# Two-block transformer forward pass with modulated attention, MLP and four attention branches

A Trainium2 kernel in Tile, and a series of changes to it. Each change is traced through the code, then its result is given.

The kernel streams its weight matrices as items: `issue` loads each on the `nc.sync` queue into a raw tile, and for "w" items `prep` splits each half into an F32R high part `wh` and a remainder `wl`. `use_item` sums three products per weight tile in PSUM banks of tag "acc", which ScalarE or VectorE then empty. Side work such as normalisations, transposes and attention is written as generators in the queues `hp`, `lp` and `cq`, and each `tick` between matmul groups advances them. Block one uses the pool `b1`; after `b1_stack.close()`, block two uses `b2` and later `b3`. Slot counts per tag, data dependencies between tiles and the order in which the code emits work on each engine order everything.

## The inputs

The reference program's inputs, by name, type and shape:

~~~text
x: float32 [1, 256, 2048]
c: float32 [1, 2048]
ctx: float32 [1, 256, 2048]
c_ctx: float32 [2048]
norm_attn_w: float32 [1, 2048]
norm_mlp_w: float32 [1, 2048]
w_ada: float32 [1, 2048, 12288]
b_ada: float32 [1, 12288]
w_in: float32 [1, 2048, 2560]
attn_sink: float32 [1, 16]
pool_w: float32 [1, 4, 256, 256]
pool_scale: float32 [1, 1024]
w_out: float32 [1, 2048, 2048]
w_mlp_up: float32 [1, 2048, 8192]
w_mlp_down: float32 [1, 8192, 2048]
final_norm_w: float32 [2048]
norm_w_2: float32 [1, 2048]
w_in_2: float32 [1, 2048, 17492]
fox_b_f_2: float32 [1, 4]
diff_lq1_2: float32 [1, 64]
diff_lk1_2: float32 [1, 64]
diff_lq2_2: float32 [1, 64]
diff_lk2_2: float32 [1, 64]
diff_subln_w_2: float32 [1, 128]
w_branch_2: float32 [1, 4, 512, 2048]
w_out_2: float32 [1, 2048, 2048]
rel_bias_2: float32 [32, 12]
final_norm_w_2: float32 [2048]
~~~

## The kernel

This version passes the check below. Parts that the changes do not touch are left out, as marked.

~~~python
from collections import deque
from contextlib import ExitStack
import concourse.bass as bass
import concourse.tile as tile
from concourse import mybir
from concourse._compat import with_exitstack
FP32 = mybir.dt.float32
F32R = mybir.dt.float32r
AF = mybir.ActivationFunctionType
OP = mybir.AluOpType
AX = mybir.AxisListType
PSUM = bass.MemoryType.PSUM
DRAM = bass.MemoryType.DRAM
D = 2048
T = 256
EPS = 1e-6
NEG = -1e30
LOWEST = -3e38
TAKEN = -3.4e38
RAW, RAW_EXTRA = 3, 2
CTX_AT = "u0"
FILL, ADA_IN, ADA_POOL, ADA_REST = 4, 10, 4, 1
LP1, LAG, LAGK = 1.1, 3, 2
RATES = (1.2, 1.2, 1.2, 1.0)
# ... lines 25 to 28 left out
def two_blocks_kernel(ctx: ExitStack, tc: tile.TileContext, I, out: bass.AP):
    nc = tc.nc
    ctx.enter_context(tc.manual_schedule())
    V, S, G, PE = nc.vector, nc.scalar, nc.gpsimd, nc.tensor
    const = ctx.enter_context(tc.tile_pool(name="const", bufs=1))
    raw_p = ctx.enter_context(tc.tile_pool(name="raw", bufs=RAW))
    w_p = ctx.enter_context(tc.tile_pool(name="w", bufs=5))
    xr = ctx.enter_context(tc.tile_pool(name="xr", bufs=8))
    nat = ctx.enter_context(tc.tile_pool(name="nat", bufs=1))
    dram = ctx.enter_context(tc.tile_pool(name="scratch", bufs=1, space=DRAM))
    ps_p = ctx.enter_context(tc.tile_pool(name="ps", bufs=1, space=PSUM))
    banks = {"acc": 4, "ada": 1, "b": 3}
    def bank(shape, name="bk", tag="b"):
        return ps_p.tile(shape, FP32, tag=tag, name=name, bufs=banks[tag])
    def xtile(tag, dt=F32R, shape=(128, 4, 256)):
        return xr.tile(list(shape), dt, tag=tag, name="x" + tag)
    def act(out_, in_, func=AF.Copy, **kw):
        S.activation(out=out_, in_=in_, func=func, **kw)
    def sub_lo(lo, full, hi):
        V.tensor_tensor(out=lo, in0=full, in1=hi.bitcast(FP32), op=OP.subtract)
    def bc(ap, shape):
        return ap.to_broadcast(shape)
    hp, lp, cq = deque(), deque(), deque()
    ctx_on = [False]
    def step(q):
        while q:
            try:
                next(q[0])
                return True
            except StopIteration:
                q.popleft()
        return False
    lp_rate, due = [1.0], [0.0]
    def beside(w):
        due[0] += w
        while due[0] >= 1:
            due[0] -= 1
            step(lp)
    def tick():
        if not step(hp) and ctx_on[0]:
            step(cq)
        beside(lp_rate[0])
    def drain(q):
        while step(q):
            pass
    items, raws, units = [], {}, []
    state = dict(issued=0, up=0, uw=0, hold=None)
    AHEAD = 3
    extra = dict(pool=None, until=0, live=0, main=0)
    from_extra, with_issue = set(), {}
    w_units, wtiles = [], {}
    accs = {}
    after_item, g_part = {}, []
    def add_w(name, parts, kt, n):
        i = len(items)
        items.append(("w", parts, kt, n))
        for h in range(2):
            units.append((i, h))
            w_units.append((i, h))
        return i
    def add_direct(kind, key, k, src):
        i = len(items)
        items.append((kind, key, k, src))
        units.append((i, 0))
        return i
    def issue():
        i = state["issued"]
        if i >= len(items):
            return
        if i < extra["until"] and extra["live"] < RAW_EXTRA:
            extra["live"] += 1
            from_extra.add(i)
            r = extra["pool"].tile([128, 2048], FP32, tag="raw", name="raw", bufs=RAW_EXTRA)
        elif extra["main"] < RAW:
            extra["main"] += 1
            r = raw_p.tile([128, 2048], FP32, tag="raw", name="raw")
        else:
            return
        state["issued"] += 1
        it = items[i]
        if i in with_issue:
            with_issue.pop(i)()
        if it[0] == "w":
            _, parts, kt, n = it
            v = r[:, 0:kt * n].rearrange("p (k n) -> p k n", k=kt)
            for src, c0, c1 in parts:
                nc.sync.dma_start(v[:, :, c0:c1], src.rearrange("(k p) n -> p k n", p=128))
            raws[i] = v
        elif it[0] == "ak":
            raws[i] = r[:, 0:4 * it[3].shape[1]].rearrange("p (k n) -> p k n", k=4)
            nc.sync.dma_start(raws[i], it[3].rearrange("(k p) n -> p k n", p=128))
        else:
            raws[i] = r.rearrange("p (k n) -> p k n", k=4)
            nc.sync.dma_start(r, it[3])
    def prep():
        if state["up"] >= len(units):
            return
        i, h = units[state["up"]]
        state["up"] += 1
        it = items[i]
        while i not in raws:
            issue()
        r = raws[i]
        if it[0] == "w":
            _, parts, kt, n = it
            kh = kt // 2
            wh = w_p.tile([128, kh, n], F32R, tag="wh", name="wh")
            wl = w_p.tile([128, kh, n], F32R, tag="wl", name="wl")
            src = r[:, h * kh:(h + 1) * kh, :]
            act(wh, src)
            sub_lo(wl, src, wh)
            wtiles[i, h] = (wh, wl)
            state["uw"] += 1
            done = h == 1
        elif it[0] == "av":
            _, key, k, _ = it
            rf = r.rearrange("p k n -> p (k n)")
            c = cst[:, k, 0:1]
            if not g_part:
                g_part.append(extra["pool"].tile([128, 2048], FP32, tag="raw", name="g_part", bufs=RAW_EXTRA))
                V.tensor_scalar(g_part[0], rf, c, None, op0=OP.mult)
            else:
                for h_ in range(2):
                    s_ = slice(1024 * h_, 1024 * h_ + 1024)
                    V.scalar_tensor_tensor(out=g_part[0][:, s_], in0=rf[:, s_], scalar=c, in1=g_part[0][:, s_],
                                           op0=OP.mult, op1=OP.add)
            done = True
        else:
            kind, key, k, _ = it
            n_k = 4 if kind == "ak" else FILL if key == ("g", 5) else 16
            n = r.shape[2]
            if k == 0:
                accs[key] = bank([128, n], "adab", "ada")
            for j in range(4):
                PE.matmul(out=accs[key][32 * j:32 * j + 32, :], lhsT=cst[:, 4 * k + j if kind == "ak" else k, :],
                          rhs=r[:, j, :], start=k == 0, stop=k == n_k - 1)
            if k == n_k - 1:
                rows = b1.tile([128, 512], FP32, tag="rows", name="rows", bufs=2)[:, 0:n]
                act(rows, accs.pop(key))
                after_item[key[0]](rows, *key[1:])
            done = True
        if done:
            raws.pop(i)
            extra["live" if i in from_extra else "main"] -= 1
            issue()
    w_used = [0]
    def next_kind():
        return items[units[state["up"]][0]][0] if state["up"] < len(units) else None
    def ahead(n=AHEAD):
        while n and state["uw"] < min(w_used[0] + AHEAD, len(w_units)) and not (
                state["hold"] is not None and state["up"] >= state["hold"] and next_kind() != "w"):
            prep()
            n -= 1
    def take(i, h, n=AHEAD):
        w_used[0] += 1
        while (i, h) not in wtiles:
            prep()
        ahead(n)
        return wtiles.pop((i, h))
    def mm3(acc, xs, wh, wl, first, last):
        hi, lo = xs
        PE.matmul(out=acc, lhsT=hi, rhs=wh, start=first, stop=False)
        PE.matmul(out=acc, lhsT=hi, rhs=wl, start=False, stop=False)
        PE.matmul(out=acc, lhsT=lo, rhs=wh, start=False, stop=last)
    def use_item(i, k0, klast, pairs, ticks=True):
        kt = items[i][2]
        kh = kt // 2
        for h in range(2):
            wh, wl = take(i, h)
            for j in range(kh):
                k = k0 + h * kh + j
                for acc, lhs in pairs:
                    mm3(acc, lhs(k), wh[:, j], wl[:, j], k == 0, k == klast)
            if ticks:
                tick()
    def new_acc(n=512):
        return bank([128, n], "acc", "acc")
    def block(idx, lhs, n=512):
        a = [new_acc(n) for _ in range(2)]
        pairs = [(a[t], (lambda k, t=t: lhs(k, t))) for t in range(2)]
        k = 0
        total = sum(items[i][2] for i in idx)
        for i in idx:
            use_item(i, k, total - 1, pairs)
            k += items[i][2]
        return a
    def pair(order, lhs, before=None):
        acc = [[new_acc() for _ in range(2)] for _ in range(2)]
        n = max(g for _, g, _ in order)
        for e, g, i in order:
            if before:
                before(g)
            use_item(i, 4 * g, 4 * n + 3, [(acc[e][t], (lambda k, t=t: lhs(k, t))) for t in range(2)])
        return acc
    def lhs_of(hi, lo):
        def f(k, t):
            s = slice(t * 128, (t + 1) * 128)
            return hi[k // 4][:, k % 4, s], lo[k // 4][:, k % 4, s]
        return f
    def w_block(w, r0, c0, kts=16, n=512):
        return [add_w("w", [(w[r0 + 512 * g:r0 + 512 * (g + 1), c0:c0 + n], 0, n)], 4, n) for g in range(kts // 4)]
    w_ada, w_in, w_out = I["w_ada"][0], I["w_in"][0], I["w_out"][0]
# ... lines 231 to 233 left out
    COLS = {"q0": 0, "q1": 512, "kv": 1024, "u0": 1536, "u1": 2048}
    win_blk = {}
    GROUPS = ((0, 2), (2, 2), (4, 4), (8, 4), (12, 4))
    LAST = len(GROUPS) - 1
    def ada_k(chunk, g, k):
        k0, n = GROUPS[g]
        c = chunk * D + k0 * 128
        add_direct("ak", ("col", chunk, g), k, w_ada[512 * k:512 * (k + 1), c:c + n * 128])
# ... lines 242 to 245 left out
    def ada_n(n):
        for _ in range(n):
            if ada_q:
                add_direct(KINDS.pop(0) if KINDS else "an", *ada_q.popleft())
# ... lines 250 to 253 left out
    IN_ORDER = (("q0", "q1", "u0", "u1", "kv"),) * LAST + (("kv", "u0", "u1", "q0", "q1"),)
# ... lines 255 to 264 left out
    def add_wo(n, g):
        wo_blk[n, g] = add_w("w", [(w_out[512 * g:512 * (g + 1), 512 * n:512 * n + 512], 0, 512)], 4, 512)
    for n in range(4):
        for g in (2, 3):
# ... lines 269 to 275 left out
    assert not ada_q
    up_blk, down_blk, fill_unit = {}, {}, []
    for k in range(16):
        ada_q.append((("g", 5), k, w_ada[128 * k:128 * (k + 1), 5 * D:6 * D]))
    KINDS.extend(["an"] * FILL + ["av"] * (16 - FILL))
    def wtile(w, r, c):
        return add_w("w", [(w[r:r + 512, c:c + 512], 0, 512)], 4, 512)
    LATE = tuple((e, g) for gs in ((0, 1, 2), (3,)) for e in (0, 1) for g in gs)
    BOTH = tuple((e, g) for g in range(4) for e in (0, 1))
    count = [0]
    for c in range(4):
        for n in range(4):
            up_blk[c, n] = []
            for e, g in BOTH if c + n == 0 else [] if c == 0 and n == 1 else [(0, g) for g in range(4)]:
                up_blk[c, n].append((e, g, wtile(w_up, 512 * g, c * 2048 + (n + e) * 512)))
                if c:
                    count[0] += 1
# ... lines 293 to 296 left out
        for n in range(4):
            down_blk[c, n] = [wtile(w_down, c * 2048 + 512 * g, n * 512) for g in range(4)]
    assert not ada_q
    def pair_w(w, r0, c0, c1, order):
        return [(e, g, wtile(w, r0 + 512 * g, (c0, c1)[e])) for e, g in order]
    in2 = {}
    for nm, c0, nb in (("dsa", DSA0, 3), ("sm", 0, 0), ("idx", IDXQ0, 2), ("fox", FOX0, 3), ("diff", DIFF0, 3),
                       ("dil", DIL0, 3), ("z", Z0, 4)):
        if nm == "sm":
            in2["sm"] = [add_w("w", [(w_in2[:, IDXK0:IDXK0 + 80], 0, 80), (w_in2[:, FOXF0:FOXF0 + 4], 80, 84)], 16, 84)]
        else:
            if nm == "dsa":
                in2["dsa", 0] = pair_w(w_in2, 0, c0, c0 + 512, LATE)
            for j in range(2 if nm == "dsa" else 0, nb):
                in2[nm, j] = w_block(w_in2, 0, c0 + 512 * j)
    br_blk = {}
    for n in range(4):
        for b in range(4):
            in2["gate", b, n] = w_block(w_in2, 0, GATE0 + b * D + n * 512)
            br_blk[b, n] = [add_w("w", [(w_br[b, :, n * 512:(n + 1) * 512], 0, 512)], 4, 512)]
    wo2_blk = [pair_w(w_out2, 0, 0, 512, LATE), *(w_block(w_out2, 0, 512 * n) for n in (2, 3))]
    ident = const.tile([128, 128], FP32, name="ident")
    nc.sync.dma_start(ident, I["ident"])
    b1_stack = ctx.enter_context(ExitStack())
    b1 = b1_stack.enter_context(tc.tile_pool(name="b1", bufs=2, reuse_waits="tile"))
    def rows_of(dst, r0, nm, n):
        a = I[nm]
        S.dma_start(dst[r0:r0 + n, :], bass.AP(tensor=a.tensor, offset=a.offset, ap=[[128, n], [1, 128]]))
    crows = b1.tile([32, 128], FP32, name="crows", bufs=1)
    rows_of(crows, 0, "c", 16)
    rows_of(crows, 16, "c_ctx", 16)
    extra.update(pool=b1, until=up_blk[1, 0][0][2])
    for _ in range(2):
        issue()
    xn = nat.tile([128, 2, D], FP32, tag="n1", name="xn")
    cn = nat.tile([128, 2, D], FP32, tag="n2", name="cn")
    def load_x(t):
        def f():
            nc.sync.dma_start(xn[:, t], I["x"][0, t * 128:(t + 1) * 128, :])
        return f
    def load_ctx(t):
        def f():
            nc.sync.dma_start(cn[:, t], I["ctx"][0, t * 128:(t + 1) * 128, :])
        return f
    c1 = b1.tile([128, C1_N], FP32, name="c1", bufs=1)
    vrows = b1.tile([72, 128], FP32, name="vrows", bufs=1)
    brows = b1.tile([96, 128], FP32, name="brows", bufs=1)
    rows_of(brows, 0, "b_ada", 96)
    S.dma_start(c1, I["c1"])
    for r0, nm, n in ((0, "norm_attn_w", 16), (16, "norm_mlp_w", 16), (32, "final_norm_w", 16), (48, "norm_w_2", 16),
                      (64, "pool_scale", 8)):
        rows_of(vrows, r0, nm, n)
    with_issue[2] = load_x(0)
    with_issue[3] = load_x(1)
    with_issue[win_blk["q1", 0]] = load_ctx(0)
    with_issue[win_blk["u0", 0]] = load_ctx(1)
    for _ in range(RAW + RAW_EXTRA - 2):
        issue()
    sink = b1.tile([128, 8, 2, 2], FP32, name="sink", bufs=1)
    a = I["attn_sink"]
    sink1 = b1.tile([128, 16], FP32, name="sink1", bufs=1)
    G.dma_start(sink1, bass.AP(tensor=a.tensor, offset=a.offset, ap=[[0, 128], [1, 16]]))
    gb = {}
    def gate_bias(chunk):
        gb[chunk] = b1.tile([128, 512], FP32, tag="gb", name="gb", bufs=1)
        G.memset(gb[chunk], 0.0)
        a = I["b_ada"]
        for n in range(4):
            G.dma_start(gb[chunk][32 * n:32 * n + 1, :], bass.AP(tensor=a.tensor, offset=a.offset + chunk * D + n * 512,
                                                                 ap=[[512, 1], [1, 512]]))
    ones = const.tile([128, 128], FP32, name="ones")
    G.memset(ones, 1.0)
    half_neg = const.tile([128, 8], FP32, name="half_neg")
    G.memset(half_neg, -0.5)
    warm = b1.tile([128, 1], FP32, name="warm", bufs=1)
# ... lines 372 to 374 left out
    sg = b1.tile([128, 32], FP32, name="sg", bufs=1)
    act(sg, bk, AF.Sigmoid)
    cst = b1.tile([128, 16, 32], FP32, name="cst", bufs=1)
# ... lines 378 to 380 left out
    vt = const.tile([128, 72], FP32, name="vt")
    bt = const.tile([128, 96], FP32, name="bt")
    naw, nmw, fnw, nw2, psc = (vt[:, a:b] for a, b in ((0, 16), (16, 32), (32, 48), (48, 64), (64, 72)))
    fnw2c = const.tile([128, 16], FP32, name="fnw2c")
    def vectors():
        bk = bank([128, 4, 128])
        PE.transpose(bk[:, 0, 0:72], vrows, ident[0:72, 0:72])
        PE.transpose(bk[:, 1, 0:96], brows, ident[0:96, 0:96])
        V.tensor_copy(out=vt, in_=bk[:, 0, 0:72])
        V.tensor_copy(out=bt, in_=bk[:, 1, 0:96])
        V.tensor_tensor(out=fnw2c, in0=fnw, in1=nw2, op=OP.mult)
    gate_bias(2)
    identr = b1.tile([128, 128], F32R, name="identr", bufs=1)
    V.tensor_copy(out=identr, in_=ident)
    maskr = b1.tile([128, 2, 128], F32R, name="maskr", bufs=1)
    mask = b1.tile([128, 2, 128], FP32, tag="p", name="mask")
    G.dma_start(mask, I["mask"])
    V.tensor_copy(out=maskr, in_=mask)
    sink8 = b1.tile([128, 8, 2, 2], FP32, name="sink8", bufs=1)
    V.tensor_copy(out=sink, in_=bc(sink1.rearrange("p (a e) -> p a e", e=2)[:, :, None, :], [128, 8, 2, 2]))
    V.tensor_scalar(sink8, sink, 8.0, None, op0=OP.mult)
    def rstd_of(ss, n, name, width=D):
        r = const.tile([128, n], FP32, tag="rstd", name=name, bufs=6)
        V.tensor_scalar(r, ss, 1.0 / width, EPS, op0=OP.mult, op1=OP.add)
        G.tensor_tensor(out=r, in0=r, in1=half_neg[:, 0:n], op=OP.pow)
        return r
    def squares(x2d, ss_col, pool, j=None):
        if j is None:
            j = pool.tile([128, 512], FP32, tag="rm", name="junk")
        act(j, x2d, AF.Square, accum_out=ss_col)
    ss0 = const.tile([128, 4, 4], FP32, name="ss0")
    sum0 = const.tile([128, 4], FP32, name="sum0")
    def first_norm(src, t, i):
        for q in range(4):
            squares(src[:, t, q * 512:(q + 1) * 512], ss0[:, i, q:q + 1], b1)
        V.tensor_reduce(out=sum0[:, i:i + 1], in_=ss0[:, i], axis=AX.X, op=OP.add)
        r = rstd_of(sum0[:, i:i + 1], 1, "rs0")
        V.tensor_scalar(src[:, t], src[:, t], r, None, op0=OP.mult)
    for t in range(2):
        first_norm(xn, t, t)
    def ctx_norm():
        for t in range(2):
            first_norm(cn, t, 2 + t)
            yield
    sh_col = const.tile([128, 16, 2], FP32, name="sh_col")
    sc_col = const.tile([128, 16, 2], FP32, name="sc_col")
    shm_col = const.tile([128, 16], FP32, name="shm_col")
    scm_col = const.tile([128, 16], FP32, name="scm_col")
    hx, hc = [], []
    def scaled(src, hi, lo, sc):
        act(hi, src, scale=sc)
        V.scalar_tensor_tensor(out=lo, in0=src, scalar=sc, in1=hi.bitcast(FP32), op0=OP.mult, op1=OP.subtract)
    def affine(src, hi, lo, pr, k0, sc, sh):
        v = b1.tile([128, 2, 256], FP32, tag="v", name="v")
        for j in range(2):
            k = k0 + 2 * pr + j
            act(v[:, j], src[:, j], AF.Identity, scale=sc[:, k:k + 1], bias=sh[:, k:k + 1])
        act(hi[:, 2 * pr:2 * pr + 2], v)
        sub_lo(lo[:, 2 * pr:2 * pr + 2], v, hi[:, 2 * pr:2 * pr + 2])
    cq.append(ctx_norm())
    def first_cols(rows, chunk, g):
        if chunk == 0:
            colbs[g] = bank([128, 2, 4, 2], "colb")
        hp.append(first_cols_post(rows, chunk, g, colbs[g]))
        if chunk == 1:
            hp.append(h_group(g, 0))
            cq.append(h_group(g, 1))
    def first_cols_post(rows, chunk, g, colb):
        k0, n = GROUPS[g]
        for m in range(n):
# ... lines 451 to 460 left out
        yield
    def mod_cols(rows, chunk):
        bk = bank([128, 4, 4], "colr")
        for m in range(4):
# ... lines 465 to 473 left out
    after_item["mod"] = lambda rows, chunk: hp.append(mod_cols(rows, chunk))
    def g_done(rows, chunk):
        g_rows[chunk] = rows
        if chunk == 2:
            V.tensor_tensor(out=gb[2], in0=rows, in1=gb[2], op=OP.add)
            g_rows[2] = gb[2]
# ... lines 480 to 494 left out
    def emit_until(i):
        while units[state["up"]][0] < i:
            prep()
# ... lines 498 to 541 left out
    def rope(ps, nh, t, tag):
        m = b1.tile([128, 512], FP32, tag="rm", name="rm")[:, 0:nh * 64]
# ... lines 544 to 552 left out
        for a in range(nh // 4):
            r = b1.tile([128, 4, 2, 64], FP32, tag=tag, name="dup")
# ... lines 555 to 558 left out
    x1 = nat.tile([128, 2, D], FP32, tag="n1", name="x1")
    for t in range(2):
        G.dma_start(x1[:, t], I["x"][0, t * 128:(t + 1) * 128, :])
    KH, KL = [], []
    QS = []
    def dup_t(dst, src):
        PE.transpose(dst, src.rearrange("p b d -> p (b d)"), ident)
    def k_post(j):
# ... lines 567 to 569 left out
        else:
            kr = b1.tile([128, 4, 2, 64], FP32, tag="p", name="dup")
# ... lines 572 to 602 left out
    def pool(a):
# ... lines 604 to 610 left out
        for g in range(2):
# ... lines 612 to 616 left out
            pt = b1.tile([128, 2, 256], FP32, tag="p", name="pt")
# ... lines 618 to 643 left out
    QS.append(nat.tile([128, 16, 256], F32R, tag="n2", name="QS"))
# ... lines 645 to 653 left out
    negm = b1.tile([128, 32], FP32, name="negm", bufs=1)
    psum_ = b1.tile([128, 32], FP32, name="psum_", bufs=1)
    esk = b1.tile([128, 32], FP32, name="esk", bufs=1)
    rcp = b1.tile([128, 32], FP32, name="rcp", bufs=1)
    sinkf, sink8f = (e.rearrange("p a t e -> p (a t e)") for e in (sink, sink8))
    def attn1():
        sb, pb, ob, fin = {}, {}, {}, []
        for u in range(32 + 4):
            if u < 32:
# ... lines 663 to 670 left out
                mx = b1.tile([128, 1], FP32, tag="mx", name="mx")
                V.tensor_reduce(out=mx, in_=s, axis=AX.X, op=OP.max)
                V.tensor_scalar(negm[:, u:u + 1], mx, sink8f[:, u:u + 1], -0.125, op0=OP.max, op1=OP.mult)
                p = b1.tile([128, 512], FP32, tag="p", name="p")
# ... lines 675 to 679 left out
            if 0 <= w < 32 and w % 2 == 1:
# ... lines 681 to 689 left out
                if t == 1:
# ... lines 691 to 695 left out
                    rw = b1.tile([128, 2, 2, 64], FP32, tag="v", name="rw")
                    V.tensor_copy(out=rw, in_=bc(rcp[:, c].rearrange("p (t e) -> p t e", t=2)[:, :, :, None], [128, 2, 2, 64]))
                    o = b1.tile([128, 2, 128], FP32, tag="v", name="o")
# ... lines 699 to 701 left out
            if 0 <= u - 1 < 32:
# ... lines 703 to 706 left out
                pt = b1.tile([128, 4, 128], FP32, tag="pt", name="pt")
# ... lines 708 to 726 left out
    def g_row(chunk, n):
        bk = bank([128, 512], "grow")
        PE.matmul(out=bk, lhsT=bc(ident[:, 32 * n:32 * n + 1], [128, 128]), rhs=g_rows[chunk], start=True, stop=chunk == 2)
        if chunk == 5:
            PE.matmul(out=bk, lhsT=ones, rhs=g_part[0][:, n * 512:(n + 1) * 512], start=False, stop=True)
        g = b1.tile([128, 512], FP32, tag="rm", name="g")
        act(g, bk)
        return g
    fm = lhs_of(mx_hi, mx_lo)
    ss1 = const.tile([128, 2, 4], FP32, name="ss1")
    def add_gated(a, n, square):
        g = g_row(2, n)
        for t in range(2):
            o = b1.tile([128, 512], FP32, tag="rm", name="o")
            xs = x1[:, t, n * 512:(n + 1) * 512]
            V.tensor_tensor(out=o, in0=a[t], in1=g, op=OP.mult)
            V.tensor_tensor(out=xs, in0=xs, in1=o, op=OP.add)
            if square:
                squares(xs, ss1[:, t, n:n + 1], b1)
    lp.append(attn1())
    state["hold"] = 0
    for n in range(4):
# ... lines 749 to 767 left out
        del a
    while not done["scores"]:
        step(lp)
    state["hold"] = fill_unit[0]
    xTs = []
    def x1_t(n):
        xt = xtile("R", FP32)
        xTs.append(xt)
        yield
# ... lines 777 to 786 left out
    for n in (0, 2):
        acc = [[new_acc() for _ in range(2)] for _ in range(2)]
        for g in (0, 1):
            if g:
                drain(lp)
            for e in range(2):
                use_item(wo_blk[n + e, g], 4 * g, 7, [(acc[e][t], (lambda k, t=t: fm(k, t))) for t in range(2)])
                if g:
                    add_gated(acc[e], n + e, True)
                    hp.append(x1_t(n + e))
    sum1 = const.tile([128, 2], FP32, name="sum1")
    V.tensor_reduce(out=sum1, in_=ss1, axis=AX.X, op=OP.add)
    rs1 = rstd_of(sum1, 2, "rs1")
    while next_kind() == "an":
        prep()
    state["hold"] = None
    drain(hp)
    gate_bias(5)
    hm_hi, hm_lo = [], []
    rsb = bank([128, 256], "rsb")
    for t in range(2):
        dg = b1.tile([128, 128], FP32, tag="v", name="dg")
        V.tensor_scalar(dg, ident, rs1[:, t:t + 1], None, op0=OP.mult)
        PE.matmul(out=rsb[:, t * 128:(t + 1) * 128], lhsT=ones, rhs=dg, start=True, stop=True)
    def hm_group(n):
        hi, lo = xtile("X"), xtile("X")
        for pr in range(2):
            y = xTs[n][:, 2 * pr:2 * pr + 2]
            V.tensor_tensor(out=y, in0=y, in1=bc(rsb[:, None, :], [128, 2, 256]), op=OP.mult)
            for j in range(2):
                k = 4 * n + 2 * pr + j
                h = hi[:, 2 * pr + j]
                act(h, y[:, j], AF.Identity, bias=shm_col[:, k:k + 1])
                V.scalar_tensor_tensor(out=lo[:, 2 * pr + j], in0=y[:, j], scalar=shm_col[:, k:k + 1],
                                       in1=h.bitcast(FP32), op0=OP.add, op1=OP.subtract)
            if pr:
                hm_hi.append(hi)
                hm_lo.append(lo)
            yield
            if n > 1:
                yield
    def have_hm(g):
        while len(hm_hi) <= g:
            assert step(hp)
    for n in range(4):
        hp.append(hm_group(n))
    macc = nat.tile([128, 2, D], FP32, tag="n2", name="macc")
    ss2 = const.tile([128, 2, 4], FP32, name="ss2")
    x2_hi, x2_lo = [], []
    def up_post(rs, hi, lo):
        for pr in range(2):
            bk = bank([128, 2, 256])
            for j in range(2):
                for t in range(2):
                    PE.transpose(bk[:, j, t * 128:(t + 1) * 128], rs[t][:, (2 * pr + j) * 128:(2 * pr + j + 1) * 128], ident)
            v = b1.tile([128, 2, 256], FP32, tag="v", name="v")
            act(v, bk, AF.Square)
            V.tensor_copy(out=hi[:, 2 * pr:2 * pr + 2], in_=v)
            sub_lo(lo[:, 2 * pr:2 * pr + 2], v, hi[:, 2 * pr:2 * pr + 2])
            yield
    def x2_group(n):
        hi, lo = xtile("X"), xtile("X")
        yield
        for pr in range(2):
# ... lines 851 to 858 left out
                x2_hi.append(hi)
                x2_lo.append(lo)
            yield
    fh = lhs_of(hm_hi, hm_lo)
    for c in range(4):
        if c == 1:
            V.tensor_tensor(out=gb[5], in0=g_rows[5], in1=gb[5], op=OP.add)
            g_rows[5] = gb[5]
        h_hi, h_lo = [], []
        for n in range(4):
            if c + n == 0:
                both = pair(up_blk[c, n], fh, have_hm)
            a = both[n] if c == 0 and n < 2 else block([i for _, _, i in up_blk[c, n]], fh)
            rs = []
            for t in range(2):
                r = b1.tile([128, 512], FP32, tag="p", name="r")
                act(r, a[t], AF.Relu)
                rs.append(r)
            hi, lo = xtile("R"), xtile("R")
            h_hi.append(hi)
            h_lo.append(lo)
            hp.append(up_post(rs, hi, lo))
        fd = lhs_of(h_hi, h_lo)
        for n in range(4):
            a = block(down_blk[c, n], fd)
            if c == 3:
                g = g_row(5, n)
# ... lines 886 to 900 left out
    r12 = const.tile([128, 2], FP32, name="r12")
    nr12 = r12
    b1_stack.close()
    b2_stack = ctx.enter_context(ExitStack())
    b2 = b2_stack.enter_context(tc.tile_pool(name="b2", bufs=2, reuse_waits="tile"))
    def wt(shape, name="w"):
        return b2.tile(list(shape), FP32, tag="w", name=name, bufs=6)
    def row_piece(r, vec, q):
        G.dma_start(r, bass.AP(tensor=vec.tensor, offset=vec.offset + q * 512, ap=[[0, 128], [1, 512]]))
        return r
    sum2 = const.tile([128, 2], FP32, name="sum2")
# ... lines 912 to 914 left out
    def x2_finish():
        parts = [(t, q) for q in range(4) for t in range(2)]
        for i in range(len(parts) + 1):
            if i:
                t, q = parts[i - 1]
                squares(x2[:, t, q * 512:(q + 1) * 512], ss1[:, t, q:q + 1], b2, wt([128, 512], "junk"))
            if i < len(parts):
                t, q = parts[i]
                xs = x2[:, t, q * 512:(q + 1) * 512]
                V.scalar_tensor_tensor(out=xs, in0=xs, scalar=rs2[:, t:t + 1], in1=rows2[q], op0=OP.mult, op1=OP.mult)
# ... lines 925 to 930 left out
    c2 = b2.tile([128, C2_N], FP32, name="c2", bufs=1)
    G.dma_start(c2, I["c2"])
    tri, allones = c2[:, C2_TRI:C2_TRI + 128], c2[:, C2_TRI + 128:C2_TRI + 256]
    trirow = c2[:, C2_TRI:C2_TRI + 256]
    relb = b2.tile([32, 12], FP32, name="relb", bufs=1)
    G.dma_start(relb, I["rel_bias_2"])
    hv = b2.tile([128, 2, 512], FP32, tag="T", name="hv")
    hot, vmask = hv[:, 0], hv[:, 1]
    G.dma_start(hot[0:32, 0:384], I["bucket_hot"])
    G.dma_start(vmask[0:12, 0:384], I["dist_mask"])
    sw8 = b2.tile([128, 128], FP32, name="sw8", bufs=1)
    a = I["diff_subln_w_2"]
    G.dma_start(sw8, bass.AP(tensor=a.tensor, offset=a.offset, ap=[[0, 128], [1, 128]]))
    lqk = b2.tile([128, 4, 64], FP32, name="lqk", bufs=1)
    for i, nm in enumerate(("diff_lq1_2", "diff_lk1_2", "diff_lq2_2", "diff_lk2_2")):
        a = I[nm]
        G.dma_start(lqk[:, i], bass.AP(tensor=a.tensor, offset=a.offset, ap=[[0, 128], [1, 64]]))
    fb = b2.tile([128, 4], FP32, name="fb", bufs=1)
    a = I["fox_b_f_2"]
    G.dma_start(fb, bass.AP(tensor=a.tensor, offset=a.offset, ap=[[0, 128], [1, 4]]))
    dist_bias = dram.tile([12, 128, 383], FP32, name="dist_bias")
    lam = b2.tile([128, 4], FP32, name="lam", bufs=1)
    def tables():
        bk = bank([128, 384], "bias")
        PE.matmul(out=bk[0:12, :], lhsT=relb, rhs=hot[0:32, 0:384], start=True, stop=True)
        vec = vmask[0:12, 0:384]
        V.tensor_tensor(out=vec, in0=bk[0:12, :], in1=vec, op=OP.add)
        G.dma_start(dist_bias, bc(vec[:, None, 0:383], [12, 128, 383]))
        yield
        V.tensor_scalar(sw8, sw8, 1.0 - (0.8 - 0.6), None, op0=OP.mult)
        for i in range(2):
            pr = b2.tile([128, 64], FP32, tag="lp", name="lp", bufs=1)
            V.scalar_tensor_tensor(out=pr, in0=lqk[:, 2 * i], scalar=1.0, in1=lqk[:, 2 * i + 1], op0=OP.mult, op1=OP.mult,
                                   accum_out=lam[:, i:i + 1])
        act(lam[:, 0:2], lam[:, 0:2], AF.Exp)
        V.tensor_tensor(out=lam[:, 2:3], in0=lam[:, 0:1], in1=lam[:, 1:2], op=OP.subtract)
        V.tensor_scalar(lam[:, 3:4], lam[:, 2:3], 0.8 - 0.6, None, op0=OP.add)
        yield
    hp.append(tables())
    def bias_tile(h0):
        t = b2.tile([128, 4, 256], FP32, tag="T", name="T")
        G.dma_start(t, bass.AP(tensor=dist_bias.tensor, offset=dist_bias.offset + h0 * 128 * 383 + 127,
                               ap=[[382, 128], [128 * 383, 4], [1, 256]]))
        return t
    f2 = lhs_of(x2_hi, x2_lo)
    QT, KT, VN, done = {}, {}, {}, {}
    def ensure(*names):
        for nm in names:
            while nm not in done:
                assert step(lp), nm
    def qk_post(nats, dst):
        yield
# ... lines 983 to 993 left out
    def proj_t(idx, a=None, names=()):
        a = a or block(idx, f2)
        ensure(*names)
        drain_r12()
        nats = []
        for t in range(2):
            n_ = b2.tile([128, 512], FP32, tag="n", name="n", bufs=4)
            act(n_, a[t], scale=r12[:, t:t + 1])
            nats.append(n_)
        dst = xtile("R", FP32)
        hp.append(qk_post(nats, dst))
        return dst
    ready = []
    def drain_r12():
        if not ready:
            drain(hp)
            ready.append(1)
    def proj_v(idx, *names):
        a = block(idx, f2)
        ensure(*names)
        dst = xtile("R", FP32, (128, 2, 512))
        for t in range(2):
            act(dst[:, t], a[t], scale=r12[:, t:t + 1])
        return dst
    def have_x2(g):
        while len(x2_hi) <= g:
            assert step(hp)
    def qkv(nm, names=((), ())):
        a = pair(in2[nm, 0], f2, have_x2) if nm == "dsa" else (None, None)
        QT[nm] = proj_t(in2[nm, 0], a[0], names[0])
        KT[nm] = proj_t(in2.get((nm, 1)), a[1], names[0])
        VN[nm] = proj_v(in2[nm, 2], *names[1])
    onat = None
    UNITS = ((0, (0, 1, 2, 3), 128), (1, (0, 1), 256), (1, (2, 3), 256))
    def raw_scores(nm, u, part=None):
        t, hs, nk = UNITS[u]
        p = slice(0, 128) if part is None else slice(64 * part, 64 * part + 64)
        s = bank([128, len(hs), nk], "s")
        for i, h in enumerate(hs):
            PE.matmul(out=s[:, i, :], lhsT=QT[nm][p, h, t * 128:(t + 1) * 128], rhs=KT[nm][p, h, 0:nk],
                      start=True, stop=True)
        return s
    def biased(s, u, scale, bias):
        t, hs, nk = UNITS[u]
        L = wt([128, len(hs), nk], "L")
        b = bias[t] if isinstance(bias, tuple) else bias
        b = b[:, hs[0]:hs[-1] + 1, b.shape[2] - nk:]
        V.scalar_tensor_tensor(out=L, in0=s, scalar=scale, in1=b, op0=OP.mult, op1=OP.add)
        return L
    def tops(L, nh):
        st = b2.tile([128, 3, 4], FP32, tag="st", name="st", bufs=8)
        V.tensor_reduce(out=st[:, 0, 0:nh], in_=L, axis=AX.X, op=OP.max)
        V.tensor_scalar(st[:, 1, 0:nh], st[:, 0, 0:nh], -1.0, None, op0=OP.mult)
        return L, st
    def exps(u, x):
        L, st = x
        for i in range(len(UNITS[u][1])):
            act(L[:, i], L[:, i], AF.Exp, bias=st[:, 1, i:i + 1], accum_out=st[:, 2, i:i + 1])
        return x
    def turn(e, u):
# ... lines 1054 to 1058 left out
        pt = b2.tile([128, 4, 128], FP32, tag="pt", name="pt")
# ... lines 1060 to 1064 left out
    def times_v(nm, pt, u):
        t, hs, nk = UNITS[u]
        nj = nk // 128
        o = bank([128, len(hs), 128], "o")
        for i, h in enumerate(hs):
            for j in range(nj):
                PE.matmul(out=o[:, i, :], lhsT=pt[:, i * nj + j, :], rhs=VN[nm][:, j, h * 128:(h + 1) * 128],
                          start=j == 0, stop=j == nj - 1)
        return o
    def out_view(b, u):
        t, hs, nk = UNITS[u]
        return onat[:, b, t, hs[0] * 128:(hs[-1] + 1) * 128].rearrange("p (h d) -> p h d", h=len(hs))
    def pipelined(stages, n=3):
        live = {}
        for i in range(n + len(stages) - 1):
            for k, f in enumerate(stages):
                if 0 <= i - k < n:
                    live[i - k] = f(i - k, live.get(i - k))
                    yield
    def store(b):
        def f(u, x):
            nm, pt, r = x
            nh = len(UNITS[u][1])
            o = times_v(nm, pt, u)
            V.tensor_tensor(out=out_view(b, u), in0=o, in1=bc(r[:, 0:nh, None], [128, nh, 128]), op=OP.mult)
        return f
    def turned(nm):
        def f(u, x):
            e, st = x
            nh = len(UNITS[u][1])
            V.reciprocal(out=st[:, 0, 0:nh], in_=st[:, 2, 0:nh])
            return nm, turn(e, u), st[:, 0]
        return f
    SC = 128.0 ** -0.5
    def dsa(qi, ki, w4):
# ... lines 1100 to 1102 left out
        for t in range(2):
            nk = 128 * (t + 1)
            sc = b2.tile([128, 256], FP32, tag="sc", name="sc")
# ... lines 1106 to 1123 left out
            for rnd in range(8):
                m8 = b2.tile([128, 8], FP32, tag="m8", name="m8")
# ... lines 1126 to 1133 left out
        def first(u, _):
            t, hs, nk = UNITS[u]
            L = biased(raw_scores("dsa", u), u, SC, bias)
            V.tensor_tensor(out=L, in0=L, in1=bc(keep[t][:, None, 0:nk], [128, len(hs), nk]), op=OP.add)
            return tops(L, len(hs))
        yield from pipelined((first, exps, turned("dsa"), store(0)))
        done["dsa"] = 1
    def fox(f_nat):
        drain(hp)
        f = b2.tile([128, 5, 8], FP32, name="f", bufs=1)
# ... lines 1144 to 1165 left out
        cq = b2.tile([128, 2, 4], FP32, name="cq", bufs=1)
# ... lines 1167 to 1171 left out
        a0 = b2.tile([128, 4, 128], FP32, name="a0", bufs=1)
        a1 = b2.tile([128, 4, 256], FP32, tag="T", name="a1")
# ... lines 1174 to 1186 left out
        yield
        def first(u, _):
            return tops(biased(raw_scores("fox", u), u, SC, (a0, a1)), len(UNITS[u][1]))
        yield from pipelined((first, exps, turned("fox"), store(1)))
        done["fox"] = 1
    def diff():
        drain(hp)
        bias = bias_tile(4)
        def part(i):
            return lambda u: tops(biased(raw_scores("diff", u, i), u, 0.125, bias), len(UNITS[u][1]))
        def first(u, _):
            return part(0)(u)
        def second(u, x):
            exps(u, x)
            return x, part(1)(u)
        def third(u, x):
            exps(u, x[1])
            return x
# ... lines 1205 to 1215 left out
        def fifth(u, e):
            return turn(e, u)
        def sixth(u, pt):
            nh = len(UNITS[u][1])
            ps = times_v("diff", pt, u)
            st = b2.tile([128, 3, 4], FP32, tag="st", name="st", bufs=8)
            j = wt([128, 512], "junk")
            for i in range(nh):
                act(j[:, 0:128], ps[:, i], AF.Square, scale=2.0 ** -70, accum_out=st[:, 1, i:i + 1])
            return ps, st
        def seventh(u, x):
            nh = len(UNITS[u][1])
            ps, st = x
            V.tensor_scalar(st[:, 2, 0:nh], st[:, 1, 0:nh], 2.0 ** -12, None, op0=OP.is_lt)
            o = wt([128, nh, 128], "o")
            V.tensor_tensor(out=o, in0=ps, in1=bc(st[:, 2, 0:nh, None], [128, nh, 128]), op=OP.mult)
            return o, st
        def eighth(u, x):
            nh = len(UNITS[u][1])
            o, st = x
            j = wt([128, 512], "junk")
            for i in range(nh):
                act(j[:, 0:128], o[:, i], AF.Square, accum_out=st[:, 0, i:i + 1])
            return x
        def last(u, x):
            nh = len(UNITS[u][1])
            o, st = x
            rs = rstd_of(st[:, 0, 0:nh], nh, "rsd", 128)
            ov = out_view(2, u)
            for i in range(nh):
                V.scalar_tensor_tensor(out=ov[:, i], in0=o[:, i], scalar=rs[:, i:i + 1], in1=sw8, op0=OP.mult, op1=OP.mult)
        yield from pipelined((first, second, third, fourth, fifth, sixth, seventh, eighth, last))
        done["diff"] = 1
    def dil():
        drain(hp)
        bias = bias_tile(8)
        def first(u, _):
            return tops(biased(raw_scores("dil", u), u, SC, bias), len(UNITS[u][1]))
        def third(u, x):
            t, hs, nk = UNITS[u]
            nh = len(hs)
            L, st = x
            V.tensor_tensor(out=L, in0=L, in1=bc(c2[:, None, C2_CNT + 256 - nk:C2_CNT + 256], [128, nh, nk]), op=OP.mult)
            V.tensor_reduce(out=st[:, 2, 0:nh], in_=L, axis=AX.X, op=OP.add)
            return x
# ... lines 1261 to 1263 left out
    sm = b2.tile([128, 2, 4], FP32, name="sm", bufs=1)
    w4 = b2.tile([128, 2, 16], FP32, name="w4", bufs=1)
    ki = b2.tile([128, 256], FP32, name="ki", bufs=1)
# ... lines 1267 to 1297 left out
    onat = nat.tile([128, 4, 2, 512], FP32, tag="n2", name="onat")
# ... lines 1299 to 1310 left out
    def split_t(src_of, hi, lo, pr):
        bk = bank([128, 2, 256])
        for j in range(2):
            for t in range(2):
                PE.transpose(bk[:, j, t * 128:(t + 1) * 128], src_of(2 * pr + j, t), ident)
        act(hi[:, 2 * pr:2 * pr + 2], bk)
        sub_lo(lo[:, 2 * pr:2 * pr + 2], bk, hi[:, 2 * pr:2 * pr + 2])
    def t_post(src, hi, lo):
        yield
        for pr in range(2):
            split_t(lambda k, t: src[t][:, k * 128:(k + 1) * 128], hi, lo, pr)
            yield
    for b, nm in enumerate(("dsa", "fox", "diff", "dil")):
# ... lines 1324 to 1326 left out
        for t in range(2):
            sg_ = wt([128, 512], "sg")
            act(sg_, a[t], AF.Sigmoid, scale=r12[:, t:t + 1])
            y = b2.tile([128, 512], FP32, tag="n", name="y", bufs=4)
# ... lines 1331 to 1338 left out
    merged = nat.tile([128, 2, D], FP32, tag="n2", name="merged")
# ... lines 1340 to 1344 left out
    b3 = ctx.enter_context(tc.tile_pool(name="b3", bufs=2, reuse_waits="tile"))
    fy = [lhs_of([y_hi[b]], [y_lo[b]]) for b in range(4)]
    m_hi, m_lo = [], []
    for n in range(4):
        for b in range(4):
            gs = [merged[:, t, 0:512] for t in range(2)] if n + b == 0 else []
            a = block(in2["gate", b, n], f2) if n + b else ()
            for t in range(len(a)):
                g = b3.tile([128, 512], FP32, tag="g", name="g", bufs=4)
# ... lines 1354 to 1363 left out
        if n < 3:
            hi, lo = (b3.tile([128, 4, 256], F32R, tag="M", name="M", bufs=6) for _ in range(2))
# ... lines 1366 to 1371 left out
    for q in range(4):
        w_row.append(row_piece(b3.tile([128, 512], FP32, tag="row", name="row", bufs=4), I["final_norm_w_2"], q))
    fo = lhs_of(m_hi, m_lo)
    def finish(a, n, t):
        xs = x2[:, t, n * 512:(n + 1) * 512]
        V.tensor_tensor(out=xs, in0=a[t], in1=xs, op=OP.add)
        squares(xs, ss2[:, t, n:n + 1], b3)
        if n < 3:
            V.tensor_tensor(out=xs, in0=xs, in1=w_row[n], op=OP.mult)
# ... lines 1381 to 1410 left out
_INS = ["x", "c", "ctx", "c_ctx", "norm_attn_w", "norm_mlp_w", "w_ada", "b_ada", "w_in", "attn_sink", "pool_w",
# ... lines 1412 to 1414 left out
_OUTS = [((1, 256, 2048), "float32")]
# ... lines 1416 to 1455 left out
def kernel(**inputs):
# ... lines 1457 to 1463 left out
    for name, a in [(n, inputs[n]) for n in _INS] + list(_constants().items()):
        a = _np.ascontiguousarray(a)
        arrays[f"in_{name}_dram"] = a
        args[name] = nc.dram_tensor(f"in_{name}_dram", a.shape, _mybir.dt.from_np(a.dtype), kind="ExternalInput").ap()
    outs = []
    for i, (shape, dtype) in enumerate(_OUTS):
        dt = _mybir.dt.from_np(_np.dtype(dtype))
        outs.append(nc.dram_tensor(f"out_{i}_dram", shape, dt, kind="ExternalOutput").ap())
# ... lines 1472 to 1477 left out
~~~

## The check

Each version is built for the chip and then run in the instruction-level simulator with its race detector on. The run must end, and the outputs must be finite and agree with the reference within bounds. A version can fail by a data race (a PSUM bank conflict among them), a semaphore race, a deadlock, NaN or inf, wrong values, a read of memory that it has not written, or a refusal by the build. The simulator fills memory that was never written with NaN and refuses most reads of bytes that still belong to an earlier tile. Tile gives a tile its slot at its first write; tiles of one tag take their slots in the order in which the code first writes them, while other ready work may be reordered; a deadlock over slots is found when the kernel is built.

## Change 1, to the kernel above

~~~diff
--- before.py
+++ after.py
@@ -95,6 +95,10 @@
         i = state["issued"]
         if i >= len(items):
             return
+        if items[i][1] is None:
+            raws[i] = ahead_of(i)
+            state["issued"] += 1
+            return issue()
         if i < extra["until"] and extra["live"] < RAW_EXTRA:
             extra["live"] += 1
             from_extra.add(i)
@@ -134,7 +138,7 @@
             kh = kt // 2
             wh = w_p.tile([128, kh, n], F32R, tag="wh", name="wh")
             wl = w_p.tile([128, kh, n], F32R, tag="wl", name="wl")
-            src = r[:, h * kh:(h + 1) * kh, :]
+            src = r[h] if parts is None else r[:, h * kh:(h + 1) * kh, :]
             act(wh, src)
             sub_lo(wl, src, wh)
             wtiles[i, h] = (wh, wl)
@@ -303,7 +307,7 @@
     for nm, c0, nb in (("dsa", DSA0, 3), ("sm", 0, 0), ("idx", IDXQ0, 2), ("fox", FOX0, 3), ("diff", DIFF0, 3),
                        ("dil", DIL0, 3), ("z", Z0, 4)):
         if nm == "sm":
-            in2["sm"] = [add_w("w", [(w_in2[:, IDXK0:IDXK0 + 80], 0, 80), (w_in2[:, FOXF0:FOXF0 + 4], 80, 84)], 16, 84)]
+            in2["sm"] = [add_w("w", None, 16, 84)]
         else:
             if nm == "dsa":
                 in2["dsa", 0] = pair_w(w_in2, 0, c0, c0 + 512, LATE)
@@ -315,6 +319,9 @@
             in2["gate", b, n] = w_block(w_in2, 0, GATE0 + b * D + n * 512)
             br_blk[b, n] = [add_w("w", [(w_br[b, :, n * 512:(n + 1) * 512], 0, 512)], 4, 512)]
     wo2_blk = [pair_w(w_out2, 0, 0, 512, LATE), *(w_block(w_out2, 0, 512 * n) for n in (2, 3))]
+    narrow = []
+    def ahead_of(i):
+        return narrow
     ident = const.tile([128, 128], FP32, name="ident")
     nc.sync.dma_start(ident, I["ident"])
     b1_stack = ctx.enter_context(ExitStack())
@@ -859,9 +866,34 @@
                 x2_hi.append(hi)
                 x2_lo.append(lo)
             yield
+    relb = const.tile([32, 12], FP32, name="relb")
+    dist_row = dram.tile([12, 383], FP32, name="dist_row")
+    dist_bias = dram.tile([12, 128, 383], FP32, name="dist_bias")
+    def dist_tables():
+        G.dma_start(relb, I["rel_bias_2"])
+        hot, vec = (b1.tile([128, 512], FP32, tag="rm", name=nm) for nm in ("hot", "vec"))
+        G.dma_start(hot[0:32, 0:384], I["bucket_hot"])
+        G.dma_start(vec[0:12, 0:384], I["dist_mask"])
+        for _ in range(8):
+            yield
+        bk = bank([128, 384], "bias")
+        PE.matmul(out=bk[0:12, :], lhsT=relb, rhs=hot[0:32, 0:384], start=True, stop=True)
+        vec = vec[0:12, 0:384]
+        V.tensor_tensor(out=vec, in0=bk[0:12, :], in1=vec, op=OP.add)
+        for _ in range(2):
+            yield
+        G.dma_start(dist_row, vec[:, 0:383])
+        yield
+    def repeat(h):
+        def f():
+            nc.sync.dma_start(dist_bias[h], bass.AP(tensor=dist_row.tensor, offset=dist_row.offset + h * 383, ap=[[0, 128], [1, 383]]))
+        return f
+    for h in range(12):
+        with_issue[down_blk[1, 0][0] + h] = repeat(h)
     fh = lhs_of(hm_hi, hm_lo)
     for c in range(4):
         if c == 1:
+            lp.append(dist_tables())
             V.tensor_tensor(out=gb[5], in0=g_rows[5], in1=gb[5], op=OP.add)
             g_rows[5] = gb[5]
         h_hi, h_lo = [], []
@@ -903,6 +935,10 @@
     b1_stack.close()
     b2_stack = ctx.enter_context(ExitStack())
     b2 = b2_stack.enter_context(tc.tile_pool(name="b2", bufs=2, reuse_waits="tile"))
+    for h in range(2):
+        narrow.append(b2.tile([128, 8, 84], FP32, tag="T", name="narrow"))
+        for c0, n, at in ((IDXK0, 80, 0), (FOXF0, 4, 80)):
+            G.dma_start(narrow[h][:, :, at:at + n], w_in2[1024 * h:1024 * h + 1024, c0:c0 + n].rearrange("(k p) n -> p k n", p=128))
     def wt(shape, name="w"):
         return b2.tile(list(shape), FP32, tag="w", name=name, bufs=6)
     def row_piece(r, vec, q):
@@ -932,12 +968,6 @@
     G.dma_start(c2, I["c2"])
     tri, allones = c2[:, C2_TRI:C2_TRI + 128], c2[:, C2_TRI + 128:C2_TRI + 256]
     trirow = c2[:, C2_TRI:C2_TRI + 256]
-    relb = b2.tile([32, 12], FP32, name="relb", bufs=1)
-    G.dma_start(relb, I["rel_bias_2"])
-    hv = b2.tile([128, 2, 512], FP32, tag="T", name="hv")
-    hot, vmask = hv[:, 0], hv[:, 1]
-    G.dma_start(hot[0:32, 0:384], I["bucket_hot"])
-    G.dma_start(vmask[0:12, 0:384], I["dist_mask"])
     sw8 = b2.tile([128, 128], FP32, name="sw8", bufs=1)
     a = I["diff_subln_w_2"]
     G.dma_start(sw8, bass.AP(tensor=a.tensor, offset=a.offset, ap=[[0, 128], [1, 128]]))
@@ -948,15 +978,8 @@
     fb = b2.tile([128, 4], FP32, name="fb", bufs=1)
     a = I["fox_b_f_2"]
     G.dma_start(fb, bass.AP(tensor=a.tensor, offset=a.offset, ap=[[0, 128], [1, 4]]))
-    dist_bias = dram.tile([12, 128, 383], FP32, name="dist_bias")
     lam = b2.tile([128, 4], FP32, name="lam", bufs=1)
     def tables():
-        bk = bank([128, 384], "bias")
-        PE.matmul(out=bk[0:12, :], lhsT=relb, rhs=hot[0:32, 0:384], start=True, stop=True)
-        vec = vmask[0:12, 0:384]
-        V.tensor_tensor(out=vec, in0=bk[0:12, :], in1=vec, op=OP.add)
-        G.dma_start(dist_bias, bc(vec[:, None, 0:383], [12, 128, 383]))
-        yield
         V.tensor_scalar(sw8, sw8, 1.0 - (0.8 - 0.6), None, op0=OP.mult)
         for i in range(2):
             pr = b2.tile([128, 64], FP32, tag="lp", name="lp", bufs=1)
~~~

The change loads the "sm" weights straight into two `narrow` tiles instead of raw slots, and builds the distance bias during the MLP through `dist_row` and twelve `repeat` DMAs. Two things are to be checked: whether the raw tiles that `issue` requests once `prep` has counted the "sm" item can always get a slot, and whether `dist_tables` writes `dist_row` before any `repeat` reads it.

For "sm", `issue` sets `raws[i] = ahead_of(i)` and never reaches `extra["main"] += 1`, yet `prep` still lowers "main" when the item is done. From then on the counter reads 2 while three raw tiles are held, so `issue` requests a fourth against `RAW` = 3. That load waits on `nc.sync` for the oldest raw tile. The oldest tile's own load was issued before it; its readers, `act(wh, src)` and `sub_lo(wl, src, wh)`, run on other engines and need `w_p` slots, which matmuls on earlier loaded weights free. Nothing in that chain needs the waiting load.

`dist_tables` writes `dist_row` in its eleventh step: eight yields, two more, then the DMA. `drain(lp)` has emptied `lp`, and even at 1.0, the lowest rate printed, a tick is one step. Issuing `down_blk[1, 0][0]` requires all but at most two earlier items finished, so the fourteenth of the 16 up items of `c == 1` is prepared. With `AHEAD` = 3, that means 25 halves taken and 24 ticks passed. Every `repeat` is emitted after the write, and the tracked dependency on `dist_row` makes it wait.

Verdict: it passes the check.

Result: the version passed the check.

## Change 2, on top of change 1

This one passes the check and is taken as given; a later change starts from it.

~~~diff
--- before.py
+++ after.py
@@ -167,12 +167,14 @@
                 PE.matmul(out=accs[key][32 * j:32 * j + 32, :], lhsT=cst[:, 4 * k + j if kind == "ak" else k, :],
                           rhs=r[:, j, :], start=k == 0, stop=k == n_k - 1)
             if k == n_k - 1:
-                rows = b1.tile([128, 512], FP32, tag="rows", name="rows", bufs=2)[:, 0:n]
+                rows = b1.tile([128, 512], FP32, tag="rows", name="rows", bufs=1)[:, 0:n]
                 act(rows, accs.pop(key))
                 after_item[key[0]](rows, *key[1:])
             done = True
         if done:
             raws.pop(i)
+            if it[1] is None:
+                return
             extra["live" if i in from_extra else "main"] -= 1
             issue()
     w_used = [0]
@@ -809,37 +811,65 @@
     state["hold"] = None
     drain(hp)
     gate_bias(5)
-    hm_hi, hm_lo = [], []
+    hm = []
     rsb = bank([128, 256], "rsb")
     for t in range(2):
         dg = b1.tile([128, 128], FP32, tag="v", name="dg")
         V.tensor_scalar(dg, ident, rs1[:, t:t + 1], None, op0=OP.mult)
         PE.matmul(out=rsb[:, t * 128:(t + 1) * 128], lhsT=ones, rhs=dg, start=True, stop=True)
     def hm_group(n):
-        hi, lo = xtile("X"), xtile("X")
         for pr in range(2):
+            x = xtile("X", shape=(128, 2, 2, 256))
             y = xTs[n][:, 2 * pr:2 * pr + 2]
             V.tensor_tensor(out=y, in0=y, in1=bc(rsb[:, None, :], [128, 2, 256]), op=OP.mult)
             for j in range(2):
                 k = 4 * n + 2 * pr + j
-                h = hi[:, 2 * pr + j]
+                h = x[:, j, 0]
                 act(h, y[:, j], AF.Identity, bias=shm_col[:, k:k + 1])
-                V.scalar_tensor_tensor(out=lo[:, 2 * pr + j], in0=y[:, j], scalar=shm_col[:, k:k + 1],
+                V.scalar_tensor_tensor(out=x[:, j, 1], in0=y[:, j], scalar=shm_col[:, k:k + 1],
                                        in1=h.bitcast(FP32), op0=OP.add, op1=OP.subtract)
-            if pr:
-                hm_hi.append(hi)
-                hm_lo.append(lo)
+            hm.append(x)
             yield
             if n > 1:
                 yield
     def have_hm(g):
-        while len(hm_hi) <= g:
+        while len(hm) <= 2 * g + 1:
             assert step(hp)
     for n in range(4):
         hp.append(hm_group(n))
     macc = nat.tile([128, 2, D], FP32, tag="n2", name="macc")
     ss2 = const.tile([128, 2, 4], FP32, name="ss2")
     x2_hi, x2_lo = [], []
+    def turned_post(us, hi, lo):
+        for pr, u in enumerate(us):
+            v = b1.tile([128, 2, 256], FP32, tag="v", name="v")
+            V.scalar_tensor_tensor(out=v, in0=u, scalar=0.0, in1=u, op0=OP.max, op1=OP.mult)
+            act(hi[:, 2 * pr:2 * pr + 2], v)
+            yield
+            sub_lo(lo[:, 2 * pr:2 * pr + 2], v, hi[:, 2 * pr:2 * pr + 2])
+            yield
+    def turned_block(idx, hi, lo):
+        a = [new_acc() for _ in range(4)]
+        us = []
+        for q, i in enumerate(idx):
+            ws = [take(i, h) for h in range(2)]
+            for m in range(4):
+                s = slice(128 * m, 128 * m + 128)
+                for k in range(4 * q, 4 * q + 4):
+                    wh, wl = ws[k // 2 % 2]
+                    x = hm[k // 2][:, k % 2]
+                    first = [(a[m], wh, x.rearrange("p e t -> p (e t)")), (a[m][:, 0:256], wl, x[:, 0])]
+                    for n, (to, w, x_) in enumerate(reversed(first) if k == 15 else first):
+                        PE.matmul(out=to, lhsT=w[:, k % 2, s], rhs=x_, start=k + n == 0, stop=k == 15 and n == 1)
+                if q == 3:
+                    if m % 2 == 0:
+                        us.append(b1.tile([128, 2, 256], FP32, tag="p", name="u"))
+                    t = b1.tile([128, 256], FP32, tag="t", name="t")
+                    act(t, a[m][:, 256:512])
+                    V.tensor_tensor(out=us[-1][:, m % 2], in0=a[m][:, 0:256], in1=t, op=OP.add)
+                if m % 2:
+                    tick()
+        hp.append(turned_post(us, hi, lo))
     def up_post(rs, hi, lo):
         for pr in range(2):
             bk = bank([128, 2, 256])
@@ -890,7 +920,9 @@
         return f
     for h in range(12):
         with_issue[down_blk[1, 0][0] + h] = repeat(h)
-    fh = lhs_of(hm_hi, hm_lo)
+    def fh(k, t):
+        s = slice(t * 128, (t + 1) * 128)
+        return hm[k // 2][:, k % 2, 0, s], hm[k // 2][:, k % 2, 1, s]
     for c in range(4):
         if c == 1:
             lp.append(dist_tables())
@@ -900,16 +932,18 @@
         for n in range(4):
             if c + n == 0:
                 both = pair(up_blk[c, n], fh, have_hm)
-            a = both[n] if c == 0 and n < 2 else block([i for _, _, i in up_blk[c, n]], fh)
-            rs = []
-            for t in range(2):
-                r = b1.tile([128, 512], FP32, tag="p", name="r")
-                act(r, a[t], AF.Relu)
-                rs.append(r)
             hi, lo = xtile("R"), xtile("R")
             h_hi.append(hi)
             h_lo.append(lo)
-            hp.append(up_post(rs, hi, lo))
+            if c == 0 and n < 2:
+                rs = []
+                for t in range(2):
+                    r = b1.tile([128, 512], FP32, tag=("p", "rm")[n], name="r")
+                    act(r, both[n][t], AF.Relu)
+                    rs.append(r)
+                hp.append(up_post(rs, hi, lo))
+            else:
+                turned_block([i for _, _, i in up_blk[c, n]], hi, lo)
         fd = lhs_of(h_hi, h_lo)
         for n in range(4):
             a = block(down_blk[c, n], fd)
~~~

## Change 3, on top of change 1

~~~diff
--- before.py
+++ after.py
@@ -173,6 +173,8 @@
             done = True
         if done:
             raws.pop(i)
+            if it[1] is None:
+                return
             extra["live" if i in from_extra else "main"] -= 1
             issue()
     w_used = [0]
~~~

The change makes `prep` return after popping an item whose second field is None, skipping the decrement of `extra` and the call of `issue`. Two things are to be checked: whether `extra["main"]` then equals the number of raw tiles held from `raw_p`, and whether the items after "sm" are still issued without the skipped call.

In `issue`, the branch for `items[i][1] is None` raises neither counter for that item, because "sm" lives in the two `narrow` tiles and holds no raw slot. Every other item raises "live" or "main" once in `issue` and lowers it once in `prep`. Field 1 of the other "w" items is a list, and that of "ak", "an" and "av" items is a key tuple, so only "sm" meets the new `return`. Rises and falls pair up, and "main" equals the tiles held from `raw_p`, at most `RAW` = 3.

The branch for "sm" ends in `return issue()`, so the call that passes it goes straight on to the next item and takes a slot if one is free. Finishing "sm" frees no raw slot; with three held, the skipped call would only have reached `else: return`. Each later item that finishes frees one slot and calls `issue` once. If `prep` met an item absent from `raws`, all items before it would be finished, so "main" would be 0 and `while i not in raws` would issue it.

Verdict: it passes the check.

Result: the version passed the check.

## Change 4, on top of change 2

~~~diff
--- before.py
+++ after.py
@@ -938,7 +938,7 @@
             if c == 0 and n < 2:
                 rs = []
                 for t in range(2):
-                    r = b1.tile([128, 512], FP32, tag=("p", "rm")[n], name="r")
+                    r = b1.tile([128, 512], FP32, tag="p", name="r")
                     act(r, both[n][t], AF.Relu)
                     rs.append(r)
                 hp.append(up_post(rs, hi, lo))
~~~

The change puts the `r` tiles of both first up-projection blocks under tag "p", where the second block's had used "rm". Two things are to be checked: whether the second block's `act` into `r` can get "p" slots before `turned_block` needs the "acc" banks it reads, and whether the `us` tiles of `turned_block` get "p" slots after `up_post` has read every `r`.

Tag "p" of `b1` has two slots, and the two `r` tiles of `n == 0` take both. Their readers are the transposes of `up_post`: `pr` 0 reads columns 0 to 255 of both tiles, `pr` 1 reads the rest, one `hp` step each. No tick stands between the blocks of `n == 0` and `n == 1`, so the next `act(r, both[n][t], AF.Relu)` waits for `pr` 1. Meanwhile `both[1]` keeps two of the four "acc" banks.

`turned_block` for `n == 2` gives `a[0]` and `a[1]` the banks of `both[0]`. The first tick follows `m` = 1 and the second `m` = 3, so `pr` 1 stands on TensorE behind the matmuls into `a[2]`. The Trainium skill's PSUM page states that matmuls start in program order. `a[2]` needs a bank of `both[1]`, which needs the waiting `act`, which needs `pr` 1: the circle closes. That `act` also blocks ScalarE's later `act(wh, src)`, so the three raw slots stay held and the next load waits.

The `us` tiles come at `q == 3`, after six ticks and four `up_post` steps; that order is sound but never reached.

Verdict: it deadlocks.

Result: the version deadlocked.

~~~text
DeadlockException: Deadlock detected!
Tile raw_4085 (needed by I-4086, InstDMACopy from kernel.py::119) is waiting for a slot of tag 'raw' (without tag= or offset=, a tile's tag is its name) of pool 'raw' (bufs=3); all of that tag's slots are held by raw_3885, raw_3925, raw_3965.
Tile r_4071 (needed by I-4072, InstActivation from kernel.py::46) is waiting for a slot of tag 'p' of pool 'b1' (bufs=2); all of that tag's slots are held by r_4065, r_4067.
Tile acc_4079 (needed by I-4116, InstMatmult from kernel.py::863) is waiting for a slot of tag 'acc' (without tag= or offset=, a tile's tag is its name) of pool 'ps' (bufs=4); all of that tag's slots are held by acc_3737, acc_3738, acc_4077, acc_4078.
If the tiles on a line above must be live at the same time, raise bufs= for their tag or give some of them another tag.
[cut]
~~~

## Change 5, on top of change 3

~~~diff
--- before.py
+++ after.py
@@ -970,6 +970,12 @@
     G.dma_start(c2, I["c2"])
     tri, allones = c2[:, C2_TRI:C2_TRI + 128], c2[:, C2_TRI + 128:C2_TRI + 256]
     trirow = c2[:, C2_TRI:C2_TRI + 256]
+    relb = b2.tile([32, 12], FP32, name="relb", bufs=1)
+    G.dma_start(relb, I["rel_bias_2"])
+    hv = b2.tile([128, 2, 512], FP32, tag="T", name="hv")
+    hot, vmask = hv[:, 0], hv[:, 1]
+    G.dma_start(hot[0:32, 0:384], I["bucket_hot"])
+    G.dma_start(vmask[0:12, 0:384], I["dist_mask"])
     sw8 = b2.tile([128, 128], FP32, name="sw8", bufs=1)
     a = I["diff_subln_w_2"]
     G.dma_start(sw8, bass.AP(tensor=a.tensor, offset=a.offset, ap=[[0, 128], [1, 128]]))
@@ -980,8 +986,15 @@
     fb = b2.tile([128, 4], FP32, name="fb", bufs=1)
     a = I["fox_b_f_2"]
     G.dma_start(fb, bass.AP(tensor=a.tensor, offset=a.offset, ap=[[0, 128], [1, 4]]))
+    dist_bias = dram.tile([12, 128, 383], FP32, name="dist_bias")
     lam = b2.tile([128, 4], FP32, name="lam", bufs=1)
     def tables():
+        bk = bank([128, 384], "bias")
+        PE.matmul(out=bk[0:12, :], lhsT=relb, rhs=hot[0:32, 0:384], start=True, stop=True)
+        vec = vmask[0:12, 0:384]
+        V.tensor_tensor(out=vec, in0=bk[0:12, :], in1=vec, op=OP.add)
+        G.dma_start(dist_bias, bc(vec[:, None, 0:383], [12, 128, 383]))
+        yield
         V.tensor_scalar(sw8, sw8, 1.0 - (0.8 - 0.6), None, op0=OP.mult)
         for i in range(2):
             pr = b2.tile([128, 64], FP32, tag="lp", name="lp", bufs=1)
~~~

The change restores the block-two loads of `relb`, `hot` and `vmask` and the computation of `dist_bias` in `tables`, while the earlier `dist_tables` path stays. Two things are to be checked: whether `hv` can get a "T" slot beside the two `narrow` tiles before anything that frees them depends on it, and whether `bias_tile` reads a `dist_bias` that has been completely written.

Tag "T" of `b2` has two slots, and the `narrow` tiles, loaded first on the GpSimd queue, take both. `hv` needs `narrow[0]` freed, that is, read by `act(wh, src)` and `sub_lo` for "sm", half 0. `LATE` gives the first "dsa" pair 8 items and `in2["dsa", 2]` adds 4, so this is unit 24 counted from the first "dsa" unit. With five `wh` slots it needs the matmuls of unit 19, which belong to `in2["dsa", 2]` and run in `proj_v`.

`qkv` calls `proj_t` before `proj_v`, and its `drain_r12` drains `hp`, so the first step of `tables` is emitted before unit 19's matmuls. Its `PE.matmul` reads `hot`, a view of `hv`. TensorE keeps matmuls in program order, so `hv` waits for `narrow[0]`, that for unit 19, and that for `hot`. With five `wh` slots at most filled, preparation stops, the three raw slots stay held, and the next load on `nc.sync` waits too.

For `dist_bias`, `diff` and `dil` run `drain(hp)` before `bias_tile`, so the new table's write is emitted ahead of those reads; execution never gets there.

Verdict: it deadlocks.

Result: the version deadlocked.

~~~text
DeadlockException: Deadlock detected!
Tile hv_8825 (needed by I-8826, InstDMACopy from kernel.py::977) is waiting for a slot of tag 'T' of pool 'b2' (bufs=2); all of that tag's slots are held by narrow_8802, narrow_8805.
Tile raw_9138 (needed by I-9139, InstDMACopy from kernel.py::119) is waiting for a slot of tag 'raw' (without tag= or offset=, a tile's tag is its name) of pool 'raw' (bufs=3); all of that tag's slots are held by raw_9016, raw_9056, raw_9095.
If the tiles on a line above must be live at the same time, raise bufs= for their tag or give some of them another tag.
  line 1510, in kernel: with _tile.TileContext(nc) as tc:
~~~
